# A change to a kernel

A Trainium2 kernel in raw Bass for eight cores. Each change is traced through the code before it is run; then its result is given, and at the end why.

## The inputs

From the reference program:

~~~python
D_MODEL = 1024
BATCH = 4
SEQ = 8192
DEPTH = 1
Q_BLOCK = 128
EPS = 1e-6
FOX_WIDTH = D_MODEL // 2
FOX_HEAD_DIM = 64
FOX_HEADS = FOX_WIDTH // FOX_HEAD_DIM
S5_WIDTH = D_MODEL // 2
S5_GROUP = 16
S5_GROUPS = S5_WIDTH // S5_GROUP
S5_STATE = 64
DT_MIN = 1e-3
DT_MAX = 1e-1
PROJ_SIZES = (FOX_WIDTH, FOX_WIDTH, FOX_WIDTH, FOX_HEADS, FOX_WIDTH,
              S5_WIDTH, S5_WIDTH,
              D_MODEL, D_MODEL)
PROJ_WIDTH = sum(PROJ_SIZES)
def setup_inputs(seed: int = 0) -> dict:
    key = jax.random.key(seed)
    ks = jax.random.split(key, 24)
    D, L, G, P, Cg = D_MODEL, DEPTH, S5_GROUPS, S5_STATE, S5_GROUP
    f32 = jnp.float32
    def nrm(k, shape, fan_in, s=1.0):
        return s * jax.random.normal(k, shape, f32) * fan_in ** -0.5
    x = jax.random.normal(ks[0], (BATCH, SEQ, D), f32)
    c = jax.random.normal(ks[1], (BATCH, D), f32)
    w_ada = nrm(ks[2], (L, D, 3 * D), D, 0.3)
    b_ada = 0.02 * jax.random.normal(ks[3], (L, 3 * D), f32)
    g_norm = 1.0 + 0.05 * jax.random.normal(ks[4], (L, D), f32)
    w_in = nrm(ks[5], (L, D, PROJ_WIDTH), D)
    b_f = 3.0 + 0.5 * jax.random.normal(ks[6], (L, FOX_HEADS), f32)
    n_idx = jnp.arange(P, dtype=f32)
    a_re = -0.5 + 0.01 * jax.random.normal(ks[7], (L, G, P), f32)
    a_im = jnp.broadcast_to(math.pi * n_idx, (L, G, P)) + 0.01 * jax.random.normal(ks[8], (L, G, P), f32)
    log_dt = jax.random.uniform(ks[9], (L, G), f32, math.log(DT_MIN), math.log(DT_MAX))
    b_re = nrm(ks[10], (L, G, P, Cg), 2 * Cg)
    b_im = nrm(ks[11], (L, G, P, Cg), 2 * Cg)
    c_re = nrm(ks[12], (L, G, Cg, P), 2 * P)
    c_im = nrm(ks[13], (L, G, Cg, P), 2 * P)
    d_skip = jax.random.normal(ks[14], (L, S5_WIDTH), f32)
    w_glu = nrm(ks[15], (L, S5_WIDTH, S5_WIDTH), S5_WIDTH)
    b_glu = 0.02 * jax.random.normal(ks[16], (L, S5_WIDTH), f32)
    w_up_a = nrm(ks[17], (L, FOX_WIDTH, D), FOX_WIDTH)
    w_up_b = nrm(ks[18], (L, S5_WIDTH, D), S5_WIDTH)
    w_out = nrm(ks[19], (L, D, D), D)
    g_final = 1.0 + 0.05 * jax.random.normal(ks[20], (D,), f32)
    return {"x": x, "c": c, "w_ada": w_ada, "b_ada": b_ada, "g_norm": g_norm,
            "w_in": w_in, "b_f": b_f, "a_re": a_re, "a_im": a_im, "log_dt": log_dt,
            "b_re": b_re, "b_im": b_im, "c_re": c_re, "c_im": c_im, "d_skip": d_skip,
            "w_glu": w_glu, "b_glu": b_glu, "w_up_a": w_up_a, "w_up_b": w_up_b,
            "w_out": w_out, "g_final": g_final}
~~~

## The kernel

This version passes the check below. Parts that the changes do not touch are left out, as marked.

~~~python
import math
import numpy as np
import ml_dtypes
from contextlib import ExitStack
import concourse.bass as bass
import concourse.mybir as mybir
from concourse.bass_utils import run_bass_kernel_spmd
F32 = mybir.dt.float32
BF16 = mybir.dt.bfloat16
I32 = mybir.dt.int32
AF = mybir.ActivationFunctionType
ALU = mybir.AluOpType
# ... lines 13 to 20 left out
NCH = 8
ORD = (6, 7, 5, 4, 3, 2, 1, 0)
NS = 16
# ... lines 24 to 30 left out
        self.sem = sem
# ... lines 32 to 36 left out
def build(NB=8):
    nc = bass.Bass("TRN2", target_bir_lowering=False)
    K = Ctx()
    K.nc = nc
# ... lines 41 to 44 left out
    K.x = din("x", [T, D])
    K.cT = din("cT", [128, 8])
    K.w_ada = din("w_ada", [D, 3 * D])
    K.bada_col = din("bada_col", [128, 24])
    K.bgate_rep = din("bgate_rep", [128, D])
    K.gn_col = din("gn_col", [128, 8])
    K.w_in = din("w_in", [D, PW])
    K.bf_rep = din("bf_rep", [128, 32])
    K.w_glu = din("w_glu", [512, 512])
    K.bglu_col = din("bglu_col", [128, 4])
    K.w_up_a = din("w_up_a", [512, D])
    K.w_up_b = din("w_up_b", [512, D])
    K.w_out = din("w_out", [D, D])
    K.gfin_rep = din("gfin_rep", [128, D])
    K.s5_lam = din("s5_lam", [32, 2, 2, 64])
    K.s5_ldt = din("s5_ldt", [128, 32])
    K.s5_b = din("s5_b", [128, 32, 16])
    K.s5_bs = din("s5_bs", [128, 32, 16])
    K.s5_c = din("s5_c", [512, 2, 2, 64])
    K.s5_d = din("s5_d", [128, 32])
    K.ident_b = din("ident_b", [128, 128], BF16)
    K.ident_f = din("ident_f", [128, 128])
    K.perm_in = din("perm_b", [128, 128], BF16)
    K.tri_in = din("tri_f", [128, 128])
    K.msk_in = din("msk_b", [128, 128], BF16)
    K.tmask = din("tmask", [128, 128])
    K.pid = din("pid", [128, 128])
    K.nvec = din("nvec", [128, 512])
    K.ones_in = din("ones_rows", [3, T], BF16)
    K.first_in = din("first", [128, 2])
    K.out = nc.dram_tensor("out", [T // 2, D], F32, kind="ExternalOutput").ap()
    K.hT_d = dscr("hT_d", [NCH, 128, 8, 512], BF16)
    K.K_d = dscr("K_d", [8, KR, T], BF16)
    K.Q_d = dscr("Q_d", [8, KR, T // 2], BF16)
    K.V_d = dscr("V_d", [8, 128, 64, 65], BF16)
    K.yaT_d = dscr("yaT_d", [NCH, 128, 4, 512], BF16)
    K.U_d = dscr("U_d", [2, 2, 32, 16, 8, 256], BF16)
    K.M_d = dscr("M_d", [32, 128, 10, 128], BF16)
    K.tab_d = dscr("tab_d", [32, 128, 2, 512], BF16)
    K.y_d = dscr("y_d", [8, 512, 512], BF16)
    K.wo_d = dscr("wo_d", [128, 8, D], BF16)
    with ExitStack() as es:
        K.sem = lambda name: es.enter_context(nc.semaphore(name))
        def sb(name, shape, dt=F32, stack=es):
            return stack.enter_context(nc.sbuf_tensor(name, list(shape), dt))
        def ps(name, shape, dt=F32, stack=es):
            return stack.enter_context(nc.psum_tensor(name, list(shape), dt))
        K.sb = sb
        K.ps = ps
        K.cst = sb("cst", [128, 4])
        K.id_b = sb("id_b", [128, 128], BF16)
        K.id_f = sb("id_f", [128, 128])
        K.perm = sb("perm", [128, 128], BF16)
        K.tri = sb("tri", [128, 128])
        K.msk = sb("msk", [128, 128], BF16)
        K.ones_f = sb("ones_f", [128, 128])
        K.first = sb("first_s", [128, 2])
        K.modc = sb("modc", [128, 16])
        K.acol = sb("acol", [128, 8])
        K.phi = sb("phi", [128, 32])
        K.mag16 = sb("mag16", [128, 32])
        K.w32 = sb("w32", [128, 8, 256])
        K.scr = sb("s5_scr", [128, 1280])
        K.cc = [sb(f"s5_C{i}T", [128, 32, 16]) for i in range(2)]
# ... lines 109 to 111 left out
        K.Kc = [kv[0:KR, i * 1024:(i + 1) * 1024] for i in range(NKV)]
        K.Vc = [vv[:, i * 520:(i + 1) * 520].rearrange("p (t e) -> p t e", t=8) for i in range(NKV)]
        K.Qb = [qv[i // 2][0:KR, (i % 2) * 512:(i % 2) * 512 + 512] for i in range(3)]
        K.s_kv = [K.sem(f"a_kv{i}") for i in range(NKV)]
        K.s_q = [K.sem(f"a_q{i}") for i in range(3)]
# ... lines 117 to 120 left out
NE = 25
NKV = 4
def front_plan():
    W = Ctx()
    W.blocks = []
    for s in range(NS):
        units = [(kind, s, i) for kind in ("Vu" if s == NS - 1 else "uV") for i in range(4)]
        if 1 <= s <= 4:
            units.insert(4, ("G", s, s - 1))
        units += [(kind, s, i) for kind in ("K",) + (("Q",) if s % 2 else ()) for i in range(4)]
        W.blocks.append(units)
    W.uses = [key for units in W.blocks for key in units]
    W.at = {key: i for i, key in enumerate(W.uses)}
    W.by, W.na, W.nd = {}, [], []
    a = d = 0
    turn = 0
    for key in W.uses:
        if key[0] == "G":
            W.by[key] = "D"
        elif key[1] == 0:
            W.by[key] = "A"
        else:
            W.by[key] = "AAD"[turn % 3]
            turn += 1
        a += W.by[key] == "A"
        d += W.by[key] == "D"
        W.na.append(a)
        W.nd.append(d)
    n = len(W.uses)
    W.pe, W.act, W.dve, W.sp = [[[] for _ in range(n)] for _ in range(4)]
    def first(s):
        return W.at[W.blocks[s][0]]
    squares = [None, first(0), first(1) + 3, first(2), first(3) + 1, first(3) + 13] + [first(s - 2) + 8 for s in range(6, NS)]
    turns = [None, (7, 9, 10, 11), (11, 12, 14, 15), (8, 9, 10, 11), (9, 11, 12, 14)] + [(4, 6, 7, 9)] * (NS - 5)
    for s in range(1, NS):
# ... lines 156 to 162 stand in the diff
            (W.dve if k % 2 else W.act)[t + 1].append(("turned", s, k))
    for g in range(32):
        t = 15 + (9 * g) // 2
        W.dve[t].append(("P", g))
        W.dve[t + 1].append(("Q", g))
        W.pe[t + 4].append(("m", g))
        W.act[t + 5].append(("m", g))
        W.dve[t + 5].append(("m", g))
        W.sp[t + 6].append(("m", g))
    for b in range(16):
        t = 161 + 4 * b
        W.dve[t].append(("t", b))
        W.act[t + 2].append(("t", b))
        W.sp[t + 3].append(("t", b))
    for sl in range(4):
        W.pe[sl + 10].append(("c", sl))
        W.dve[sl + 11].append(("c", sl))
    for q in range(4):
        t = W.at[("G", q + 1, q)]
        if q < 3:
            W.sp[t + 1].append(("wa", q + 1))
        t = first(5) + 12 * q
        W.sp[t - 10].append(("wi", q))
        W.dve[t].append(("wo", q))
        W.sp[t + 1].append(("wo", q))
    for ch in range(NCH):
# ... lines 189 to 196 stand in the diff
    W.sp[W.at[("K", NS - 1, 2)]].append(("first",))
    for half in range(2):
        for fc in range(4):
            W.sp[W.at[("u", 8 * half + 7, fc)] + 1].append(("u", half, fc))
    return W
def front(K):
    nc = K.nc
    pe, act, dve, pool, sp = nc.tensor, nc.scalar, nc.vector, nc.gpsimd, nc.sync
    W = front_plan()
    blocks, uses, at, by = W.blocks, W.uses, W.at, W.by
    NPF = 3
    XT = (2, 3, 0, 1)
    with ExitStack() as st:
        def sb(name, shape, dt=F32):
            return K.sb(name, shape, dt, st)
        def ps(name, shape, dt=F32):
            return K.ps(name, shape, dt, st)
        uT = sb("p_uT", [128, 4, 16, 256], BF16)
        wk = sb("wk", [128, 8, 512], BF16)
        wu = sb("wu", [128, 8, 512], BF16)
        wv = sb("wv", [128, 8, 512], BF16)
        wq = sb("wq", [128, 8, 512], BF16)
        wf = sb("wf", [128, 8, 8], BF16)
        xt = sb("p_x", [128, 4, D])
        hn = [sb(f"p_hn{i}", [128, 4, D], BF16) for i in range(2)]
        hT = [sb(f"p_hT{i}", [128, 8, 512], BF16) for i in range(2)]
        Ks = [sb(f"p_K{i}", [128, 4, 512], BF16) for i in range(2)]
        Qs = sb("p_Q", [128, 4, 512], BF16)
        Vs = [sb(f"p_V{i}", [128, 8, 4, 65], BF16) for i in range(2)]
        ss = [sb(f"p_ss{i}", [128, 4]) for i in range(2)]
        rstd = [sb(f"p_rstd{i}", [128, 4]) for i in range(2)]
        bf_s = sb("p_bf", [128, 8, 4])
        lg = [sb(f"p_lg{i}", [128, 8, 2, 4]) for i in range(2)]
        Tt = sb("p_Tt", [128, 8, 2, 4])
        PS_ = sb("p_pairs", [128, 8, 4])
# ... lines 232 to 235 left out
        R = [sb(f"p_R{i}", [64, 3, 128], BF16) for i in range(2)]
        RN = [sb(f"p_RN{i}", [64, 3, 128], BF16) for i in range(2)]
        cT_s = sb("cT_s", [128, 8])
        bada_s = sb("bada_s", [128, 24])
        gn_s = sb("gn_s", [128, 8])
        gate_bc = sb("gate_bc", [128, D])
        bg_s = sb("bg_s", [128, 256])
        w32, scr = K.w32, K.scr
        ada = [uT[:, i].rearrange("p e n -> p (e n)").bitcast(F32) for i in range(4)]
        ada += [w[:].rearrange("p k n -> p (k n)").bitcast(F32) for w in (hT[1], wq, wk)] + [w32[:].rearrange("p k n -> p (k n)")]
        mod_row = [w[0:1].rearrange("p f n -> p (f n)").bitcast(F32) for w in Ks]
        ar, ai, dt_, zr, zi = [sb("s5_" + n, [128, 32]) for n in ("ar", "ai", "dt", "zr", "zi")]
        th, sh, am1r, am1i, rl2, kr, ki, tq = [sb(f"s5_sm{i}", [128, 32]) for i in range(8)]
        smi = sb("s5_smi", [128, 32], I32)
        big = sb("s5_big", [128, 9, NE * 32])
        ZR, ZI, MAG, SN, CS, w1, w2, ALR, ALI = [big[:, i].rearrange("p (k g) -> p k g", k=NE) for i in range(9)]
        wi = gate_bc[:, 0:NE * 32].bitcast(I32).rearrange("p (k g) -> p k g", k=NE)
        CAt = big[:, 0, 0:17 * 32].rearrange("p (k g) -> p k g", k=17)
        CBt = big[:, 1, 0:17 * 32].rearrange("p (k g) -> p k g", k=17)
        big1 = big[:].rearrange("p i n -> p (i n)")
        cTrep = big1[:, 1600:2624].rearrange("p (k n) -> p k n", k=8)
        wo16 = big1[:, 1600:2624].bitcast(BF16).rearrange("p (k n) -> p k n", k=8)
        tk = big1[:, 0:1024].rearrange("p (g n) -> p g n", g=2)
        rr = big1[:, 1024:2048].rearrange("p (g n) -> p g n", g=2)
        ra = big1[:, 2048:3072].rearrange("p (g n) -> p g n", g=2)
        tcs = [big1[:, 3072 + 1024 * i:4096 + 1024 * i].bitcast(BF16).rearrange("p (g c n) -> p g c n", g=2, c=2) for i in range(2)]
        nv = sb("tab_nv", [128, 512])
        sgn = sb("s5_sgn", [128, 1])
        Bn = sb("s5_Bn", [128, 32, 16])
        Bs = sb("s5_Bs", [128, 32, 16])
        P3 = [sb(f"s5_P{i}", [128, 3, 16, 8], BF16) for i in range(2)]
        Q17 = [sb(f"s5_Q{i}", [128, 17, 16], BF16) for i in range(2)]
        c_in = scr[:, 0:1024].rearrange("p (s n) -> p s n", s=4)
        lam_in = scr[0:32, 1024:1280]
        u1, u2 = scr[:, 0:384], scr[:, 384:768]
        CrT, CiT = K.cc
        Dcol = sb("s5_Dcol", [128, 32])
# ... lines 273 to 279 stand in the diff
        pmd = ps("s5_psd", [128, 256])
        misc = ps("p_misc", [128, 512])
        pmq = pma[:, 0:256]
        prow = [PF[0][0:1], PF[1][0:1], PF[2][0:1], misc[0:1]]
        ptb = pma[:, 256:384].bitcast(BF16).rearrange("p (d q) -> p d q", d=2)
        pfg = misc[:, 0:32].rearrange("p (t h) -> p t h", t=4)
        pcum, ptot = misc[:, 32:96], misc[:, 96:160]
        pgt = misc[0:64, 160:288]
        s_idb = K.sem("f_id_b")
        s_dt = K.sem("f_s5_in_dt")
        s_fst = K.sem("f_first")
        s_cst = K.sem("f_const")
        s_s5a = K.sem("f_s5_in_lam_c")
        s_s5b = K.sem("f_s5_in_rest")
        s_cin = K.sem("f_s5_in_c")
        s_small = K.sem("f_small")
        s_ones = K.sem("f_ones")
        s_bf = K.sem("f_bf")
        s_cT = K.sem("f_cT")
        s_adw = [K.sem(f"f_ada_w{i}") for i in range(8)]
        s_ada = K.sem("f_ada")
        s_row = K.sem("f_row")
        s_g1 = K.sem("p_G_copied")
        s_col = K.sem("f_col")
        s_mod = K.sem("f_mod")
        s_tp = K.sem("f_tp")
        s_tpc = K.sem("f_tp_copied")
        s_arg = K.sem("f_act_arg")
        s_fun = K.sem("f_act_fun")
        s_crep = K.sem("f_crep")
        s_w32 = K.sem("f_w32")
        s_bg = K.sem("f_bg")
        s_gate = K.sem("f_gate_bc")
        s_wo = K.sem("f_wo_mul")
        s_wos = K.sem("f_wo_st")
        s_PQ = K.sem("f_PQ")
# ... lines 316 to 322 stand in the diff
        s_wu, s_wv, s_wk, s_wq = [K.sem("f_w" + n) for n in "uvkq"]
        s_x = [K.sem(f"p_x{i}") for i in range(4)]
        s_xq = [K.sem(f"p_x_pool{i}") for i in range(4)]
        s_sq = K.sem("p_sq")
        s_cst0 = K.sem("f_cst")
        s_sr = K.sem("p_root")
        s_rs = K.sem("p_rstd")
        s_hnp = K.sem("p_hn_pool")
        s_hnd = K.sem("p_hn_dve")
        s_tr = K.sem("p_tr")
        s_hTa = K.sem("p_hT_act")
        s_hTd = K.sem("p_hT_dve")
        s_pf = K.sem("p_pf")
        s_pfa = K.sem("p_pf_act")
        s_pfd = K.sem("p_pf_dve")
        s_one = K.sem("p_V_ones")
        s_f = K.sem("p_f")
        s_lg = K.sem("p_lg")
        s_lf = K.sem("p_lg_act")
        s_cum = K.sem("p_cum")
        s_G = K.sem("p_G")
        s_gt = K.sem("p_G_turned")
        s_R = K.sem("p_rows")
        s_rst = [K.sem(f"p_rows_st{i}") for i in range(2)]
        s_hst = K.sem("p_hT_st")
        s_kst = [K.sem(f"p_K_st{i}") for i in range(2)]
        s_vst = [K.sem(f"p_V_st{i}") for i in range(2)]
        s_qst = K.sem("p_Q_st")
        s_uh = [K.sem(f"p_u_st{i}") for i in range(4)]
        s_v = K.sem("f_dve")
        def evicted(engine, key):
            i = at[key]
            if by[key] == "A":
                engine.wait_ge(s_pfa, W.na[i])
            else:
                engine.wait_ge(s_pfd, W.nd[i])
# ... lines 359 to 364 stand in the diff
                sp.wait_ge(s_vst[i], 16 * 8)
# ... lines 366 to 380 stand in the diff
                sp.wait_ge(s_ones, 256)
                sp.wait_ge(s_wo, 4)
                sp.wait_ge(s_PQ, 64)
                sp.wait_ge(s_qst, 32 * (g + 1))
                sp.wait_ge(s_rst[0], 256 * (g // 2 + 1))
                sp.wait_ge(s_rst[1], 256 * (g // 2))
                for i in range(2):
                    sp.wait_ge(s_kst[i], 32 * NKV)
                    sp.wait_ge(s_vst[i], 16 * NKV)
                for h in range(3):
                    sp.dma_start(out=K.Qb[h], in_=K.Q_d[h, :, g * 512:(g + 1) * 512]).then_inc(K.s_q[h], 16)
                for c in range(NKV):
                    sp.dma_start(out=K.Kc[c], in_=K.K_d[0, :, c * 1024:(c + 1) * 1024]).then_inc(K.s_kv[c], 16)
                    sp.dma_start(out=K.Vc[c], in_=K.V_d[0, :, 8 * c:8 * c + 8, :]).then_inc(K.s_kv[c], 16)
            def event(key):
                kind = key[0]
                if kind == "first":
                    first_keys()
                    return
                if kind == "m":
# ... lines 401 to 407 stand in the diff
                    sp.dma_start(out=K.tab_d[2 * b:2 * b + 2].rearrange("g p c n -> p g c n"), in_=tcs[b % 2]).then_inc(s_tst[b % 2], 16)
                elif kind == "wa":
                    q = key[1]
                    sp.wait_ge(s_pf, at[("G", q, q - 1)] + 1)
                    sp.dma_start(out=w32[:], in_=K.w_ada[:, 2048 + q * 256:2048 + (q + 1) * 256].rearrange("(kc p) n -> p kc n", p=128)).then_inc(s_w32, 16)
                    sp.wait_ge(s_gate, q)
                    sp.dma_start(out=bg_s[:], in_=K.bgate_rep[:, q * 256:(q + 1) * 256]).then_inc(s_bg, 16)
                elif kind == "wi":
                    q = key[1]
                    if q == 0:
                        sp.wait_ge(s_pf, at[("G", 4, 3)] + 1)
                    else:
                        sp.wait_ge(s_wo, q)
                    sp.dma_start(out=w32[:], in_=K.w_out[:, q * 256:(q + 1) * 256].rearrange("(kc p) n -> p kc n", p=128)).then_inc(s_w32, 16)
                elif kind == "wo":
                    q = key[1]
                    sp.wait_ge(s_wo, q + 1)
# ... lines 425 to 436 stand in the diff
                    for d in range(2):
                        sp.dma_start(out=K.U_d[half, d, 8 * fc:8 * fc + 8].rearrange("g c i n -> (g c) i n"),
                                     in_=uT[:, fc, 8 * d:8 * d + 8, :]).then_inc(s_uh[fc], 16)
            sp.dma_start(out=cT_s[:], in_=K.cT).then_inc(s_cT, 16)
            sp.dma_start(out=lam_in, in_=K.s5_lam.rearrange("g a d p -> g (a d p)")).then_inc(s_s5a, 16)
            sp.dma_start(out=K.id_f[:], in_=K.ident_f).then_inc(s_s5a, 16)
            for kc in range(8):
                sp.dma_start(out=ada[kc], in_=K.w_ada[kc * 128:(kc + 1) * 128, 0:2048]).then_inc(s_adw[kc], 16)
            for dst, src in ((bada_s, K.bada_col), (gn_s, K.gn_col)):
                sp.dma_start(out=dst[:], in_=src).then_inc(s_small, 16)
            sp.dma_start(out=K.first[:], in_=K.first_in).then_inc(s_fst, 16)
            for t in XT:
                sp.wait_ge(s_hnp if t < 2 else s_hnd, t % 2 + 1)
                sp.dma_start(out=xt[:, t], in_=K.x[512 + t * 128:640 + t * 128, :]).then_inc(s_x[t], 16)
            for dst, src in ((K.tri, K.tri_in), (K.perm, K.perm_in), (K.msk, K.msk_in)):
                sp.dma_start(out=dst[:], in_=src).then_inc(s_cst, 16)
            sp.dma_start(out=c_in, in_=K.s5_c.rearrange("(s q) a d p -> q s (a d p)", q=128)).then_inc(s_cin, 16)
            sp.dma_start(out=bf_s[:], in_=K.bf_rep.rearrange("p (h t) -> p h t", h=8)).then_inc(s_bf, 16)
            for dst, src in ((Bn, K.s5_b), (Bs, K.s5_bs), (Dcol, K.s5_d), (tmask, K.tmask), (pid, K.pid), (nv, K.nvec)):
                sp.dma_start(out=dst[:], in_=src).then_inc(s_s5b, 16)
            sp.wait_ge(s_ada, 8)
            sp.dma_start(out=w32[:], in_=K.w_ada[:, 2048:2304].rearrange("(kc p) n -> p kc n", p=128)).then_inc(s_w32, 16)
            sp.dma_start(out=bg_s[:], in_=K.bgate_rep[:, 0:256]).then_inc(s_bg, 16)
            for h in range(8):
                sp.dma_start(out=K.K_d[h, 67:70, :], in_=K.ones_in).then_inc(s_ones, 16)
                sp.dma_start(out=K.Q_d[h, 64:67, :], in_=K.ones_in[:, 0:T // 2]).then_inc(s_ones, 16)
            for i in range(len(uses)):
                for key in W.sp[i]:
                    event(key)
        def pool_prog():
            def x_in(s, t):
                r0 = s * 512 + t * 128
                pool.wait_ge(s_hnp if t < 2 else s_hnd, 2 * (s - 1) + t % 2 + 1)
                pool.dma_start(out=xt[:, t], in_=K.x[r0:r0 + 128, :]).then_inc(s_xq[t], 16)
            def norm(s):
# ... lines 472 to 494 left out
            for s in range(NS):
# ... lines 496 to 507 left out
                for half in range(2):
                    pool.dma_start(out=K.K_d.rearrange("(f a) r n -> a r f n", a=2)[half, 0:64, :, s * 512:(s + 1) * 512],
                                   in_=Ks[s % 2][half * 64:half * 64 + 64]).then_inc(s_kst[s % 2], 16)
                if s % 2 == 1:
                    b = s // 2
                    both_evicted(pool, ("Q", s, 3))
                    for half in range(2):
                        pool.dma_start(out=K.Q_d.rearrange("(f a) r n -> a r f n", a=2)[half, 0:64, :, b * 512:(b + 1) * 512],
# ... lines 516 to 520 left out
        def pe_prog():
# ... lines 522 to 541 left out
            def side(key):
# ... lines 543 to 568 left out
                elif kind == "f":
                    ch = key[1]
                    pe.wait_ge(s_lf, 2 * (ch + 1))
                    lg2 = lg[ch % 2][:].rearrange("p h o t -> p (h o t)")
                    pe.matmul(pcum, lhsT=K.tri[:], rhs=lg2, start=True, stop=True)
                    pe.matmul(ptot, lhsT=K.ones_f[:], rhs=lg2, start=True, stop=True).then_inc(s_cum, 1)
                else:
                    ch = key[1]
                    pe.wait_ge(s_G, ch + 1)
# ... lines 578 to 659 left out
        def act_prog():
# ... lines 661 to 670 left out
            def root(s):
# ... lines 672 to 680 left out
                    turned_free(act, s)
                for i in range(2):
                    kc = 2 * k + i
                    mm = act.activation(out=hT[s % 2][:, kc, :], in_=turn_bank(s, k)[:, i, :], func=AF.Identity,
                                        bias=K.modc[:, kc:kc + 1], scale=K.acol[:, kc:kc + 1])
                mm.then_inc(s_hTa, 1)
            def evict(key):
                kind, s, fc = key
                p_t = PF[at[key] % NPF]
                act.wait_ge(s_pf, at[key] + 1)
                target_free(act, kind, s, fc)
                if kind == "K":
                    mm = copy(Ks[s % 2][:, fc, :], p_t[:], 1.0)
                elif kind == "Q":
                    mm = copy(Qs[:, fc, :], p_t[:], 0.125)
                elif kind == "V":
                    mm = copy(Vs[s % 2][:, :, fc, 0:64], p_t[:].rearrange("p (h e) -> p h e", h=8), 1.0)
                else:
                    o, n0 = s % 2, (s // 2) % 4 * 32
                    src = p_t[:].rearrange("p (n e) -> p e n", e=16)
                    dst = uT[:, fc, :, o * 128 + n0:o * 128 + n0 + 32]
                    if s == 0:
                        copy(dst[:, :, 0:8], src[:, :, 0:8], K.first[:, 0:1])
                        mm = copy(dst[:, :, 8:32], src[:, :, 8:32], 1.0)
                    else:
                        mm = copy(dst, src, 1.0)
                mm.then_inc(s_pfa, 1)
            def side(key):
                kind = key[0]
                if kind == "sq":
                    _, s, i = key
                    square(s, XT[i])
                    if i == 3:
                        root(s)
                elif kind == "turned":
# ... lines 716 to 731 stand in the diff
                    act.activation(out=tcs[b % 2][:, :, 1, :], in_=rr, func=AF.Sin, scale=TPI).then_inc(s_tf, 1)
                    act.wait_ge(s_ta, 2 * b + 2)
                    act.activation(out=tcs[b % 2][:, :, 0, :], in_=ra, func=AF.Sin, scale=-2 * PI, bias=K.cst[:, 2:3]).then_inc(s_tf, 1)
                else:
                    ch = key[1]
                    lg2 = lg[ch % 2][:].rearrange("p h o t -> p (h o t)")
                    act.wait_ge(s_lg, 2 * ch + 2)
                    act.activation(out=lg2, in_=lg2, func=AF.Exp, scale=-1.0).then_inc(s_lf, 1)
                    act.wait_ge(s_lf, 2 * ch + 1)
                    act.activation(out=lg2, in_=lg2, func=AF.Ln, bias=K.cst[:, 1:2], scale=1.0).then_inc(s_lf, 1)
            act.dma_start(out=dt_[:], in_=K.s5_ldt).then_inc(s_dt, 16)
            for t in XT:
                act.dma_start(out=xt[:, t], in_=K.x[t * 128:(t + 1) * 128, :]).then_inc(s_x[t], 16)
            act.dma_start(out=K.id_b[:], in_=K.ident_b).then_inc(s_idb, 16)
            act.wait_ge(s_dt, 16)
            act.activation(out=dt_[:], in_=dt_[:], func=AF.Exp).then_inc(s_fun, 1)
            act.wait_ge(s_arg, 1)
            act.activation(out=MAG, in_=ZR, func=AF.Exp).then_inc(s_fun, 1)
            act.activation(out=th[:], in_=zr[:], func=AF.Tanh, scale=0.5).then_inc(s_fun, 1)
            for t in XT:
                square(0, t)
            act.wait_ge(s_cst0, 1)
            root(0)
            act.wait_ge(s_arg, 2)
            act.activation(out=SN, in_=w1, func=AF.Sin).then_inc(s_fun, 1)
            act.wait_ge(s_arg, 3)
            act.activation(out=CS, in_=w1, func=AF.Sin).then_inc(s_fun, 1)
            act.wait_ge(s_arg, 4)
            act.activation(out=sh[:], in_=am1r[:], func=AF.Sin).then_inc(s_fun, 1)
            act.wait_ge(s_ada, 8)
            for j in range(4):
                act.activation(out=mod_row[j // 2][:, j % 2 * 512:j % 2 * 512 + 512], in_=prow[j], func=AF.Copy).then_inc(s_row, 1)
            act.wait_ge(s_mod, 1)
            turned(0, 0)
            turned(0, 2)
# ... lines 767 to 774 left out
        def dve_prog():
# ... lines 776 to 793 left out
            def root(s):
# ... lines 795 to 842 left out
            def products(k, out, a, b, fa, fb, v1, v2):
                if k >= 1:
                    dve.wait_ge(s_PQ, k)
                dve.tensor_tensor(out=v1, in0=a, in1=fa, op=ALU.mult)
                step(dve.tensor_tensor(out=v2, in0=b, in1=fb, op=ALU.mult))
                dve.tensor_tensor(out=out, in0=v1, in1=v2, op=ALU.add).then_inc(s_PQ, 1)
            def side(key):
                kind = key[0]
                if kind == "root":
                    root(key[1])
                elif kind == "turned":
                    turned(*key[1:])
                elif kind == "c":
                    sl = key[1]
                    dve.wait_ge(s_tp, 3 + sl)
                    for part, dst in enumerate((CrT, CiT)):
                        dve.tensor_copy(out=dst[:, sl * 8:(sl + 1) * 8, :],
                                        in_=(pma, pmd)[part][:, 0:128].rearrange("p (g c) -> p g c", g=8)).then_inc(s_tpc, 1)
                elif kind == "P":
                    g = key[1]
                    if g == 0:
                        dve.wait_ge(s_tpc, 10)
                        dve.wait_ge(s_s5b, 96)
                    if g >= 2:
                        dve.wait_ge(s_m, g - 1)
                    shape = [128, 3, 16, 8]
                    fa, fb = [x[:, 1:25, g].rearrange("p (b a) -> p b a", b=3).unsqueeze(2).to_broadcast(shape) for x in (ALR, ALI)]
                    a, b = [x[:, g, :].unsqueeze(1).unsqueeze(3).to_broadcast(shape) for x in (Bn, Bs)]
                    v1, v2 = [x.rearrange("p (b c a) -> p b c a", b=3, c=16) for x in (u1, u2)]
                    products(2 * g, P3[g % 2][:], a, b, fa, fb, v1, v2)
                elif kind == "Q":
                    g = key[1]
                    shape = [128, 17, 16]
                    fa, fb = [x[:, :, g].unsqueeze(2).to_broadcast(shape) for x in (CAt, CBt)]
                    a, b = [x[:, g, :].unsqueeze(1).to_broadcast(shape) for x in (CrT, CiT)]
                    v1, v2 = [x[:, 0:272].rearrange("p (a c) -> p a c", a=17) for x in (u1, u2)]
# ... lines 879 to 888 stand in the diff
                    dve.scalar_tensor_tensor(out=M_[:, 4, :], in0=pid[:], scalar=Dcol[:, g:g + 1], in1=tt[:],
                                             op0=ALU.mult, op1=ALU.add).then_inc(s_md, 1)
                elif kind == "t":
                    b = key[1]
                    if b == 0:
                        dve.wait_ge(s_wos, 64)
                    if b >= 1:
                        dve.wait_ge(s_tf, 2 * b)
                    for gg in range(2):
                        mm = dve.tensor_scalar(out=tk[:, gg, :], in0=nv[:], scalar1=K.phi[:, 2 * b + gg:2 * b + gg + 1], scalar2=MAGIC,
                                               op0=ALU.mult, op1=ALU.add)
                    step(mm)
                    step(dve.tensor_scalar(out=tk, in0=tk, scalar1=-MAGIC, scalar2=None, op0=ALU.add))
                    for gg in range(2):
                        mm = dve.scalar_tensor_tensor(out=rr[:, gg, :], in0=nv[:], scalar=K.phi[:, 2 * b + gg:2 * b + gg + 1], in1=tk[:, gg, :],
                                                      op0=ALU.mult, op1=ALU.subtract)
                    mm.then_inc(s_ta, 1)
                    dve.wait_ge(s_ta, 2 * b + 1)
                    dve.scalar_tensor_tensor(out=ra, in0=rr, scalar=-1.0, in1=rr, op0=ALU.mult, op1=ALU.max).then_inc(s_ta, 1)
                elif kind == "wo":
                    q = key[1]
                    dve.wait_ge(s_w32, 16 * (5 + q))
                    if q >= 1:
                        dve.wait_ge(s_wos, 16 * q)
                    dve.wait_ge(s_gate, 4)
                    dve.tensor_tensor(out=wo16, in0=w32[:], in1=gate_bc[:, q * 256:(q + 1) * 256].unsqueeze(1).to_broadcast([128, 8, 256]),
                                      op=ALU.mult).then_inc(s_wo, 1)
                elif kind == "f":
                    ch = key[1]
                    E_, Ep = EX[ch % 2], EX[(ch + 1) % 2]
                    dve.wait_ge(s_cum, ch + 1)
                    if ch >= 1:
                        dve.wait_ge(s_gt, ch)
                    pA = pcum.rearrange("p (h o t) -> p h o t", h=8, o=2)
                    step(dve.tensor_copy(out=Tt[:].rearrange("p h o t -> p (h o t)"), in_=ptot))
                    dve.tensor_tensor(out=PS_[:], in0=Tt[:, :, 0, :], in1=Tt[:, :, 1, :], op=ALU.add)
                    if ch == 0:
# ... lines 926 to 933 left out
                    if ch == 0:
# ... lines 935 to 937 left out
                else:
                    ch = key[1]
                    R_, N_ = R[ch % 2], RN[ch % 2]
                    dve.wait_ge(s_gt, ch + 1)
                    if ch >= 2:
                        dve.wait_ge(s_rst[ch % 2], 256 * (ch // 2))
                    dve.tensor_copy(out=g1[:], in_=pgt).then_inc(s_g1, 1)
                    dve.wait_ge(s_g1, ch + 1)
# ... lines 946 to 950 left out
                    dve.tensor_scalar(out=N_[:], in0=R_[:], scalar1=-1.0, scalar2=None, op0=ALU.mult).then_inc(s_R, 1)
# ... lines 952 to 977 left out
            root(0)
# ... lines 979 to 1019 left out
            root(1)
# ... lines 1021 to 1047 left out
def attn_tiles():
    tiles = []
    for o in range(NCH):
# ... lines 1051 to 1062 left out
def plan():
    W = Ctx()
    tiles = attn_tiles()
    W.tiles = tiles
    W.NSLOT = len(tiles) // 2
    W.first = [next(i for i, t in enumerate(tiles) if t[0] * 8 + t[1] == u) for u in range(64)]
    W.last = [W.first[u + 1] - 1 if u + 1 < 64 else len(tiles) - 1 for u in range(64)]
# ... lines 1070 to 1072 left out
    for b in range(NCH + 1):
        if b < NCH:
# ... lines 1075 to 1077 left out
        if b < NCH:
# ... lines 1079 to 1089 left out
    turned = [(W.last[8 * g + 7] // 2 + 3, [("T", g, 0), ("T", g, 1)]) for g in range(NCH)]
    due = {}
    W.units, W.bank, W.start, W.end = [], {}, {}, {}
    W.before = {}
    W.mm_at = []
# ... lines 1095 to 1143 left out
        W.end[key] = e
        W.units.append(key)
        W.bank[key] = bank
# ... lines 1147 to 1186 left out
    W.n_mm = n_mm
    dve = [e for _, e in sorted(enumerate(dve), key=lambda t: (t[1][0], t[1][1], t[0]))]
    act = [e for _, e in sorted(enumerate(act), key=lambda t: (t[1][0], t[1][1], t[0]))]
    W.end_slot = max(dve[-1][0], act[-1][0], len(n_mm)) + 1
    W.dve_at = [[k for s, _, k in dve if s == a] for a in range(W.end_slot + 1)]
    W.act_at = [[k for s, _, k in act if s == a] for a in range(W.end_slot + 1)]
    W.d1, W.dn, W.an = {}, {}, {}
    c = 0
    for _, _, key in dve:
        W.d1[key] = c + 1
        c += DVE_OPS[key[0]]
        W.dn[key] = c
    for i, (_, _, key) in enumerate(act):
        W.an[key] = i + 1
    W.pf = {key: i + 1 for i, key in enumerate(W.units)}
    return W
def stage2(K):
    nc = K.nc
    pe, act, dve, pool, sp = nc.tensor, nc.scalar, nc.vector, nc.gpsimd, nc.sync
    W = plan()
    tiles, NSLOT, first, last = W.tiles, W.NSLOT, W.first, W.last
    with ExitStack() as st:
        def sb(name, shape, dt=F32):
            return K.sb(name, shape, dt, st)
# ... lines 1211 to 1245 left out
        M = [m1[:, i * 1280:(i + 1) * 1280].rearrange("p (m q) -> p m q", m=10) for i in range(2)]
        X = [m1[:, 2560 + i * 512:2560 + (i + 1) * 512].rearrange("p (w n) -> p w n", w=2) for i in range(2)]
        t1, t2 = xj[0][:, 0:512], xj[0][:, 512:1024]
        Z, th5 = xj[1][:, 0:512], xj[1][:, 512:1024]
        xs = [xj[2][:, 0:512], xj[3][:, 0:512]]
        x2 = [xj[2][:, 512:1024], xj[3][:, 512:1024]]
        S = [ps(f"a_S{i}", [128, 1024]) for i in range(2)]
        O = [ps(f"a_O{i}", [128, 512]) for i in range(2)]
        PD = [ps(f"z_pf{i}", [128, 512]) for i in range(2)]
        banks = [PD[0][:], PD[1][:], S[0][:, 0:512], S[0][:, 512:1024], S[1][:, 0:512], S[1][:, 512:1024], O[0][:], O[1][:]]
        s_kv, s_q = K.s_kv, K.s_q
        s_qk = K.sem("a_qk")
        s_exp = K.sem("a_exp")
        s_pv = K.sem("a_pv")
        s_yst = K.sem("a_yst")
        s_pf = K.sem("z_pe")
        s_act = K.sem("z_act")
        s_dve = K.sem("z_dve")
        s_M = [K.sem(f"q_M{i}") for i in range(2)]
        s_y5 = [K.sem(f"q_st{i}") for i in range(2)]
        s_wz = K.sem("z_wz")
        s_wg = K.sem("z_wg")
        s_wu = K.sem("z_wu")
        s_wo = K.sem("z_wo")
        s_c = K.sem("z_const")
        s_bgl = K.sem("z_bgl")
        s_gf = K.sem("z_gfin")
        s_h = [K.sem(f"z_h{i}") for i in range(2)]
        s_ya = K.sem("z_ya")
        s_yb = K.sem("z_yb")
        s_x = [K.sem(f"z_x{i}") for i in range(4)]
        s_out = [K.sem(f"z_out{i}") for i in range(4)]
        pf, an, d1, dn = W.pf, W.an, W.d1, W.dn
        chunks = [(g, h, c) for g in range(NCH) for h in range(8) for c in range(ORD[g] + 1)]
        chunk_at = {key: i for i, key in enumerate(chunks)}
        chunk_last = [first[g * 8 + h] + 8 * c + 7 if c < ORD[g] else last[g * 8 + h] for g, h, c in chunks]
# ... lines 1282 to 1287 stand in the diff
                if i < NKV:
                    continue
                if c == 0 and u >= 3:
                    sp.wait_ge(s_pv, last[u - 3] + 1)
                    sp.dma_start(out=Qb[u % 3], in_=K.Q_d[h, :, ORD[g] * 512:(ORD[g] + 1) * 512]).then_inc(s_q[u % 3], 16)
                sp.wait_ge(s_pv, chunk_last[i - NKV] + 1)
                sp.dma_start(out=Kc[i % NKV], in_=K.K_d[h, :, c * 1024:(c + 1) * 1024]).then_inc(s_kv[i % NKV], 16)
                sp.dma_start(out=Vc[i % NKV], in_=K.V_d[h, :, 8 * c:8 * c + 8, :]).then_inc(s_kv[i % NKV], 16)
                if i in turned_at:
                    sp.wait_ge(s_dve, dn["T", g - 1, 1])
                    sp.dma_start(out=K.yaT_d[g - 1], in_=yaS[:]).then_inc(s_yst, 16)
            sp.wait_ge(s_dve, dn["T", NCH - 1, 1])
            sp.dma_start(out=K.yaT_d[NCH - 1], in_=yaS[:]).then_inc(s_yst, 16)
            for i in range(4):
                sp.wait_ge(s_out[i], 16 * NCH)
        def pool_prog():
            def s5_in(g):
                if g >= 2:
                    pool.wait_ge(s_pf, pf["Y", g - 2])
                    pool.wait_ge(s_dve, dn["x", g - 2])
                pool.dma_start(out=M[g % 2], in_=K.M_d[g]).then_inc(s_M[g % 2], 16)
                for half in range(2):
                    pool.dma_start(out=U[g % 2][:, :, half * 256:(half + 1) * 256], in_=K.U_d[half, :, g].rearrange("d c i n -> (c i) d n")).then_inc(s_M[g % 2], 16)
                pool.dma_start(out=tb[g % 2], in_=K.tab_d[g]).then_inc(s_M[g % 2], 16)
            def weight(dst, src, sem):
                pool.dma_start(out=dst, in_=src.rearrange("(kc p) n -> p kc n", p=128)).then_inc(sem, 16)
            def late_in(i):
                half, part = (slice(0, 512), slice(512, 1024)), (i - 6) % 2
                if i == 2:
                    pool.dma_start(out=hTb[0][:], in_=K.hT_d[ORD[0]]).then_inc(s_h[0], 16)
                elif i == 3:
                    weight(wza[:], K.w_in[:, C_ZA:C_ZA + 512], s_wz)
                elif i == 4:
                    weight(wzb[:], K.w_in[:, C_ZB:C_ZB + 512], s_wz)
                elif i == 5:
                    weight(wgl[:], K.w_glu, s_wz)
                elif i in (6, 7):
                    weight(wga[:, :, half[part]], K.w_in[:, C_GA + 512 * part:C_GA + 512 * part + 512], s_wg)
                elif i in (8, 9):
                    weight(wgb[:, :, half[part]], K.w_in[:, C_GB + 512 * part:C_GB + 512 * part + 512], s_wg)
                elif i == 10:
                    weight(wua[:], K.w_up_a, s_wu)
                elif i == 11:
                    weight(wub[:], K.w_up_b, s_wu)
                elif i == 12:
                    pool.dma_start(out=wo[:], in_=K.wo_d).then_inc(s_wo, 16)
            def x_in(b, t):
                r0 = (2 * ORD[b] + 1) * 512 + t * 128
                pool.dma_start(out=xj[t][:], in_=K.x[r0:r0 + 128, :]).then_inc(s_x[t], 16)
            def yb_in(b):
                for fc in range(4):
                    pool.dma_start(out=ybP[:, fc], in_=K.y_d[:, fc * 128:(fc + 1) * 128, ORD[b] * 64:(ORD[b] + 1) * 64].rearrange("j p n -> p j n")
                                   ).then_inc(s_yb, 16)
            K.stored_for_pool(pool)
            pool.dma_start(out=bgl[:], in_=K.bglu_col).then_inc(s_c, 16)
# ... lines 1343 to 1348 stand in the diff
                if g % 2 == 0:
                    late_in(g // 2)
                if g == 32:
                    pool.wait_ge(s_yst, 16)
                    pool.dma_start(out=yaT[:], in_=K.yaT_d[0]).then_inc(s_ya, 16)
                pool.wait_ge(s_dve, dn["yo", g - 2])
                pool.dma_start(out=K.y_d[:, (g - 2) * 16:(g - 1) * 16, :], in_=yo[g % 2][:]).then_inc(s_y5[g % 2], 16)
            for i in range(2):
                pool.wait_ge(s_y5[i], 16 * 16)
            yb_in(0)
            for t in range(4):
                x_in(0, t)
            for b in range(NCH):
                if b >= 1:
                    for t in range(4):
                        pool.wait_ge(s_dve, dn["fin", b - 1] - 3 + t)
                        n = 4 * ORD[b - 1] + t
                        pool.dma_start(out=K.out[n * 128:(n + 1) * 128, :], in_=xj[t][:]).then_inc(s_out[t], 16)
                if b + 1 < NCH:
                    if b >= 1:
                        pool.wait_ge(s_pf, pf["gb", b - 1, 7])
                    pool.dma_start(out=hTb[(b + 1) % 2][:], in_=K.hT_d[ORD[b + 1]]).then_inc(s_h[(b + 1) % 2], 16)
                    pool.wait_ge(s_dve, dn["nat", b])
                    yb_in(b + 1)
                    pool.wait_ge(s_dve, dn["za", b, 3])
                    pool.wait_ge(s_yst, 16 * (b + 2))
                    pool.dma_start(out=yaT[:], in_=K.yaT_d[b + 1]).then_inc(s_ya, 16)
                if b >= 1:
                    for t in range(4):
                        pool.wait_ge(s_out[t], 16 * b)
                        x_in(b, t)
            b = NCH - 1
            for t in range(4):
                pool.wait_ge(s_dve, dn["fin", b] - 3 + t)
                n = 4 * ORD[b] + t
                pool.dma_start(out=K.out[n * 128:(n + 1) * 128, :], in_=xj[t][:]).then_inc(s_out[t], 16)
        def pe_prog():
# ... lines 1386 to 1440 left out
            def dense():
                for key in W.units:
# ... lines 1443 to 1456 left out
                    elif kind == "Y":
                        g = key[1]
                        M_, X_ = M[g % 2], X[g % 2]
                        U_ = U[g % 2].rearrange("p d (h o n) -> p d h o n", h=2, o=2)[:, :, :, 1, :]
                        pe.matmul(p[:, 0:256], lhsT=M_[:, 4, :], rhs=U_[:, 0], start=True, stop=False)
                        yield
                        pe.matmul(p[:, 256:512], lhsT=M_[:, 5, :], rhs=U_[:, 0], start=False, stop=False)
                        yield
                        pe.matmul(p[:, 256:512], lhsT=M_[:, 4, :], rhs=U_[:, 1], start=False, stop=False)
                        yield
                        pe.wait_ge(s_dve, dn["x", g])
                        for e in range(2):
                            pe.matmul(p[:, e * 256:(e + 1) * 256], lhsT=M_[:, 6 + e, :], rhs=X_[:, 0, :], start=False, stop=False)
                            yield
                            mm = pe.matmul(p[:, e * 256:(e + 1) * 256], lhsT=M_[:, 8 + e, :], rhs=X_[:, 1, :], start=False, stop=(e == 1))
# ... lines 1472 to 1760 left out
def core_inputs(inp, b, NB=8, jc=0):
# ... lines 1762 to 1774 left out
    before, own = token_rows(jc)
    xb = np.zeros((NCH, 2, 4, 128, D), f)
    xb[:, 1] = x[own].reshape(NCH, 4, 128, D)
# ... lines 1778 to 1815 left out
~~~

## The check

Each version is built for the chip and then run in the instruction-level simulator with its race detector on. The run must end, and the outputs must be finite and agree with the reference within bounds. A version can fail by a data race, a semaphore race, a deadlock, NaN or inf, wrong values, a read of memory that it has not written, or a refusal by the build. The simulator fills memory that was never written with NaN and refuses most reads of bytes that still belong to an earlier tile.

## Change 1, to the kernel above

~~~diff
--- before.py
+++ after.py
@@ -156,7 +156,7 @@
         for i in range(4):
             W.act[squares[s] + i].append(("sq", s, i))
         if s >= 2:
-            W.dve[squares[s] + 4].append(("root", s))
+            W.dve[squares[s] + (6 if s >= 6 and s % 2 else 4)].append(("root", s))
         for k in range(4):
             t = first(s - 1) + turns[s][k]
             W.pe[t].append(("turn", s, k))
@@ -189,8 +189,9 @@
         t = W.at[("V", 2 * ch + 1, 3)]
         W.act[t + 1].append(("f", ch))
         late = 8 if ch == NCH - 1 else 10
-        W.pe[t + 4].append(("f", ch))
-        W.dve[t + 5].append(("f", ch))
+        wait = 4 if ch == NCH - 1 else 6
+        W.pe[t + wait].append(("f", ch))
+        W.dve[t + wait + 1].append(("f", ch))
         W.pe[t + late].append(("g", ch))
         W.dve[t + late + 1].append(("g", ch))
         W.sp[t + late + 2].append(("g", ch))
@@ -273,7 +274,8 @@
         tmask = sb("s5_tmask", [128, 128])
         pid = sb("s5_pid", [128, 128])
         tt = sb("s5_tt", [128, 128])
-        Mg = [sb(f"s5_M{i}", [128, 10, 128], BF16) for i in range(2)]
+        Mg = [sb(f"s5_M{i}", [128, 10, 128], BF16)[:] for i in range(2)]
+        Mg += [big1[:, 4096:4736].bitcast(BF16).rearrange("p (m q) -> p m q", m=10)]
         ptr = [ps(f"p_ptr{i}", [128, 2, 512], BF16) for i in range(2)]
         PF = [ps(f"p_pf{i}", [128, 512]) for i in range(NPF)]
         pma = ps("s5_psa", [128, 512])
@@ -316,7 +318,7 @@
         s_m = K.sem("f_m_pe")
         s_ma = K.sem("f_m_act")
         s_md = K.sem("f_m_dve")
-        s_mst = [K.sem(f"f_M_st{i}") for i in range(2)]
+        s_mst = [K.sem(f"f_M_st{i}") for i in range(3)]
         s_ta = K.sem("f_tab_arg")
         s_tf = K.sem("f_tab_fun")
         s_tst = [K.sem(f"f_tab_st{i}") for i in range(2)]
@@ -359,6 +361,13 @@
         def both_evicted(engine, key):
             engine.wait_ge(s_pfa, W.na[at[key]])
             engine.wait_ge(s_pfd, W.nd[at[key]])
+        def rows(ch):
+            sp.wait_ge(s_R, ch + 1)
+            for h in range(8):
+                sp.dma_start(out=K.K_d[h, 64:67, ch * 1024:(ch + 1) * 1024].rearrange("r (t n) -> t r n", n=128),
+                             in_=R[ch % 2][h * 8:(h + 1) * 8]).then_inc(s_rst[ch % 2], 16)
+                sp.dma_start(out=K.Q_d[h, 67:70, ch * 512:(ch + 1) * 512].rearrange("r (t n) -> t r n", n=128),
+                             in_=RN[ch % 2][h * 8 + 4:(h + 1) * 8]).then_inc(s_rst[ch % 2], 16)
         def stored_for_sp(sp):
             for i in range(2):
                 sp.wait_ge(s_kst[i], 32 * 8)
@@ -366,15 +375,21 @@
                 sp.wait_ge(s_rst[i], 16 * 16 * 4)
             sp.wait_ge(s_qst, 32 * 8)
             sp.wait_ge(s_wos, 64)
+        def rows_stored(pool):
+            for i in range(2):
+                pool.wait_ge(s_rst[i], 16 * 16 * 4)
+        K.rows_stored = rows_stored
         def stored_for_pool(pool):
+            for i in range(3):
+                pool.wait_ge(s_mst[i], 16 * len(range(i, 32, 3)))
             for i in range(2):
-                pool.wait_ge(s_mst[i], 16 * 16)
                 pool.wait_ge(s_tst[i], 16 * 8)
             for fc in range(4):
                 pool.wait_ge(s_uh[fc], 64)
             pool.wait_ge(s_hst, 16 * 8)
             pool.wait_ge(s_wos, 64)
         K.stored_for_sp, K.stored_for_pool = stored_for_sp, stored_for_pool
+        K.last_rows = lambda: rows(NCH - 1)
         def sp_prog():
             def first_keys():
                 g = ORD[0]
@@ -401,7 +416,7 @@
                     g = key[1]
                     sp.wait_ge(s_ma, g + 1)
                     sp.wait_ge(s_md, g + 1)
-                    sp.dma_start(out=K.M_d[g], in_=Mg[g % 2][:]).then_inc(s_mst[g % 2], 16)
+                    sp.dma_start(out=K.M_d[g], in_=Mg[g % 3]).then_inc(s_mst[g % 3], 16)
                 elif kind == "t":
                     b = key[1]
                     sp.wait_ge(s_tf, 2 * b + 2)
@@ -425,12 +440,8 @@
                     sp.dma_start(out=K.wo_d[:, :, q * 256:(q + 1) * 256], in_=wo16).then_inc(s_wos, 16)
                 elif kind == "g":
                     ch = key[1]
-                    sp.wait_ge(s_R, ch + 1)
-                    for h in range(8):
-                        sp.dma_start(out=K.K_d[h, 64:67, ch * 1024:(ch + 1) * 1024].rearrange("r (t n) -> t r n", n=128),
-                                     in_=R[ch % 2][h * 8:(h + 1) * 8]).then_inc(s_rst[ch % 2], 16)
-                        sp.dma_start(out=K.Q_d[h, 67:70, ch * 512:(ch + 1) * 512].rearrange("r (t n) -> t r n", n=128),
-                                     in_=RN[ch % 2][h * 8 + 4:(h + 1) * 8]).then_inc(s_rst[ch % 2], 16)
+                    if ch < NCH - 1:
+                        rows(ch)
                 else:
                     _, half, fc = key
                     both_evicted(sp, ("u", 8 * half + 7, fc))
@@ -716,16 +727,18 @@
                     turned(*key[1:])
                 elif kind == "m":
                     g = key[1]
-                    M_ = Mg[g % 2]
+                    M_ = Mg[g % 3]
                     act.wait_ge(s_m, g + 1)
-                    if g >= 2:
-                        act.wait_ge(s_mst[g % 2], 16 * (g // 2))
+                    if g >= 3:
+                        act.wait_ge(s_mst[g % 3], 16 * (g // 3))
                     copy(M_[:, 0:2, :], ptb, 1.0)
                     copy(M_[:, 2:4, 64:128], ptb[:, :, 0:64], -1.0)
                     copy(M_[:, 2:4, 0:64], ptb[:, :, 64:128], 1.0)
                     copy(M_[:, 8:10, :].rearrange("p m q -> p (m q)"), pmq, 1.0).then_inc(s_ma, 1)
                 elif kind == "t":
                     b = key[1]
+                    if b == 1:
+                        act.wait_ge(s_mst[2], 16 * len(range(2, 32, 3)))
                     if b >= 2:
                         act.wait_ge(s_tst[b % 2], 16 * (b // 2))
                     act.wait_ge(s_ta, 2 * b + 1)
@@ -879,10 +892,10 @@
                     products(2 * g + 1, Q17[g % 2][:], a, b, fa, fb, v1, v2)
                 elif kind == "m":
                     g = key[1]
-                    M_ = Mg[g % 2]
+                    M_ = Mg[g % 3]
                     dve.wait_ge(s_m, g + 1)
-                    if g >= 2:
-                        dve.wait_ge(s_mst[g % 2], 16 * (g // 2))
+                    if g >= 3:
+                        dve.wait_ge(s_mst[g % 3], 16 * (g // 3))
                     step(dve.tensor_tensor(out=tt[:], in0=pmd[:, 0:128], in1=tmask[:], op=ALU.mult))
                     dve.tensor_copy(out=M_[:, 5, :], in_=pmd[:, 128:256])
                     dve.tensor_copy(out=M_[:, 6:8, :].rearrange("p m q -> p (m q)"), in_=Q17[g % 2][:, 1:17, :].rearrange("p a c -> p (a c)"))
@@ -1282,6 +1295,7 @@
         chunk_first = [first[g * 8 + h] + 8 * c for g, h, c in chunks]
         turned_at = {next(i for i, (g, h, c) in enumerate(chunks) if g == o and chunk_first[i] >= first[8 * o] + (48 if o < NCH - 1 else 25)) for o in range(1, NCH)}
         def sp_prog():
+            K.last_rows()
             K.stored_for_sp(sp)
             for i, (g, h, c) in enumerate(chunks):
                 u = g * 8 + h
@@ -1343,6 +1357,7 @@
             s5_in(0)
             s5_in(1)
             pool.dma_start(out=gfin[:], in_=K.gfin_rep).then_inc(s_gf, 16)
+            K.rows_stored(pool)
             for g in range(2, 34):
                 if g < 32:
                     s5_in(g)
~~~

### Trace

1. Diff in order.
- DVE `root` event: slot `squares[s]+6` instead of `+4` for odd s >= 7.
- `f` events: PE `t+6`, DVE `t+7` for ch < 7; ch 7 keeps 4 and 5. `g` slots unchanged.
- `Mg`: two tensors plus a view of `big1[:, 4096:4736]`.
- `s_mst`: three semaphores.
- `rows(ch)` factored out; `rows_stored` added; `stored_for_pool` counts changed; `K.last_rows` added.
- SP `m` store, ACT and DVE `m`: `g % 3`. ACT `t`: a wait at b == 1. SP `g`: skips ch 7.
- stage2: SP calls `K.last_rows()` first; pool calls `K.rows_stored(pool)` after `gfin`.

2. Slot numbering. Blocks hold 12 units (even s) or 16 (odd s), plus four G units, 228 in all. `first(15)` = 212, V3 of s=15 is 215, and `("K",15,2)` is 222.

3. Root move. For s = 7, squares run at `first(5)+8..11` and root at `first(5)+14`. Block 5 has 16 units, so `first(6)` = `first(5)+16`, and the turns of s = 7 start at +20. Does root still precede them? Yes, for all odd s up to 15, since block s-2 is odd and has 16 units. The squares of s+1 sit at `first(s-1)+8`, +24 on the same scale, so the x reload gated by `s_hnd` has room. The turned pieces of s-1 end at +10. Even s keeps +4 because its block has only 12. At +14 the DVE has passed K and part of Q of block s-2, which need stores of s-4 only. The pool's loop order is left out, but the dependency is no later than blocks long finished.

4. `f` move. For ch < 7, t = `at[("V",2ch+1,3)]`: PE `f` t+6, DVE `f` t+7, PE `g` t+10, DVE `g` t+11. Can PE `g` block waiting for DVE `f`? PE at t+10 does `pe.wait_ge(s_G, ch + 1)`; DVE reaches t+7 needing PE units no later than about t+7, already issued. The gap of 4 between f and g is that of ch 7 (4 and 8).

5. Bank question in the same place: `pfg`, `pcum`, `ptot` and `pgt` share the `misc` bank, and the Trainium skill's PSUM page says two engines in one bank and quadrant at once collide. PE writes `pcum`/`ptot` after `s_lf >= 2(ch+1)`; the DVE reads after `s_cum`; PE writes `pgt` after `s_G`. Could a later `pfg` fall between? Units t+1..t+8 are K and Q; the next block's V starts at t+13 or later (u first). ACT's `f` at t+1 already needs `s_lg` for both halves, so `pfg` of this block is done. The `pfg` matmul lines are left out; the printed schedule puts no V unit between t and t+13, so the moved events stay inside the quiet stretch.

6. Third M buffer, place and size. 10 x 128 bf16 = 2560 bytes = 640 fp32 columns, 4096 to 4736, exact. `big` rows are 800 wide, so this is inside row 5 (4000 to 4800), `w1`. CAt ends at 544, CBt at 1344, `cTrep`/`wo16` are 1600:2624, ALR begins at 5600, and tk/rr/ra end at 3072. tcs[0] is 3072:4096 and tcs[1] is 4096:5120. Overlaps: `w1` and tcs[1].

7. `w1` against Mg[2]. The first writer is g = 2: P at slot 24, PE `m` 28, ACT and DVE `m` 29. Both engines take `wait_ge(s_m, 3)`, which follows products of `s_PQ`, which read ALR/ALI and CAt/CBt made from the prelude's SN and CS. ACT's own Sin reads of `w1` precede in its stream and are consumed before those tables exist. So the chain passes the last printed reads of `w1`; the DVE prelude that computes them is left out.

8. tcs[1] against Mg[2]. ACT at b == 1 waits `s_mst[2]` for `16 * len(range(2,32,3))` = 160 (g = 2,5,...,29, ten stores). The store for g = 29 is issued at SP slot 15+130+6 = 151; ACT `t` for b = 1 is slot 167. The SP waits before it are satisfied by earlier slots, so no cycle. Even b uses tcs[0], which Mg[2] does not touch. Odd b > 1 follows in ACT order.

9. Reuse counts. g = 3 waits `s_mst[0]` >= 16, the store of g = 0. g = 17 (slot 2): 16*5 = 80, stores 2,5,8,11,14, five. g = 31 (slot 1): 16*10 = 160, stores 1..28, ten. Only one store per semaphore is outstanding, since the next is issued after `s_ma` and `s_md` of a writer that waited. All ten sub-tiles are written: ACT 0:2, 2:4, 8:10; DVE 4, 5, 6:8. `stored_for_pool` wants 176, 176, 160: eleven, eleven, ten stores. Totals agree. The P3 and Q17 rotation still uses `g % 2` with `s_m >= g-1`, unaffected. Indexing works on APs because both tensors now end in `[:]`; the view is 3-D as well.

10. Last rows. In the old order `g` for ch 7 was SP slot 215+10 = 225, after `first_keys` at 222. Does `first_keys` need ch 7? g = 6 gives `s_rst[0] >= 1024` (ch 0,2,4,6) and `s_rst[1] >= 768` (ch 1,3,5). No. It reads K_d columns 0:4096 and Q_d block 6; ch 7 writes K_d 7168:8192 and Q_d 3584:4096. Disjoint. Later reads follow `K.stored_for_sp(sp)`, which waits both `s_rst` at 1024 after `last_rows` issued. The increments are 16 x 16 = 256 per ch, so 1024 each. The source is ordered by `s_R >= 8`.

11. Lifetime. R and RN belong to the front stack, and the DMA is now issued from stage2. Could a stage2 tile overwrite R[1] or RN[1] first? Pool writes M, U, tb 0 and 1, `bgl` and `gfin` before `rows_stored`; ACT's early exponentials may start on chunks loaded by `first_keys`. Earlier, the same reads were in flight with no `s_rst` wait on pool, ACT or DVE, only on SP; the DMA could be incomplete at the same writes. The stage2 allocations (1211 to 1245) are left out, so overlap cannot be formed. The printed lines add protection: every pool load from g = 2 on now follows `s_rst` at 1024, and SP's own loads follow `stored_for_sp`. Deadlock by that wait? It needs SP `rows(7)`, which needs only front DVE work. No cycle.

12. Weighing. No certain fault is found. Waits, counts and the aliased view agree. The riskiest new access is the ch 7 read of R/RN after the front stack closes, covered for later loads by `pool.wait_ge(s_rst[i], 16 * 16 * 4)` and for SP by `stored_for_sp`; a residual race with early stage2 writes depends on unseen layout. The riskiest alias, Mg[2] under tcs[1], is closed by the `s_mst[2]` wait at b == 1. The forecast is a pass, with a data race as the alternative.

Verdict before the run: it passes the check (chance of passing: 75 in 100).

### Result

The version passed the check.

## Why change 1 passed

A near version deadlocked:

~~~text
DeadlockException: Deadlock detected!
simulate(): machine quiescent with 5 timeline(s) still parked — deadlock:
  Core 0: PL is stuck at I-29731 (EventSemaphore): f_M_st0 (Sem145) is 176 and must be >= 256. Everything found on this core that adds to it has run; SP I-316 (DMACopy, kernel.py:418) is the last in program order.
  Core 0: DVE is stuck at I-30209 (EventSemaphore, just before kernel.py:1716): z_const (Sem212) is 0 and must be >= 16. PL I-29741 (DMACopy, kernel.py:1355) would add 16, but comes 10 instructions after I-29731, where PL is stuck.
[cut]
~~~

From that version to this one:

~~~diff
--- before.py
+++ after.py
@@ -381,6 +381,7 @@
         K.rows_stored = rows_stored
         def stored_for_pool(pool):
+            for i in range(3):
+                pool.wait_ge(s_mst[i], 16 * len(range(i, 32, 3)))
             for i in range(2):
-                pool.wait_ge(s_mst[i], 16 * 16)
                 pool.wait_ge(s_tst[i], 16 * 8)
             for fc in range(4):
~~~

The change spreads the M stores over three semaphores, so every count on them must be redone. SP issues `sp.dma_start(out=K.M_d[g], in_=Mg[g % 3]).then_inc(s_mst[g % 3], 16)` for 32 values of g: slots 0 and 1 get eleven stores each (176), slot 2 gets ten (160). `stored_for_pool` is where this could most easily have broken. It now waits `16 * len(range(i, 32, 3))`, which is 176, 176 and 160, exactly what is issued.

The near version kept `pool.wait_ge(s_mst[i], 16 * 16)`. Its run shows the effect: PL is parked because `f_M_st0` "is 176 and must be >= 256", and everything that adds to it has run. DVE's park on `z_const` follows, since the load that adds 16 sits behind that wait on PL. The rule comes from the code and the message: a wait above the total of all increments is never met.

The third buffer aliases `big1[:, 4096:4736]`, shared with `tcs[1]`. ACT's wait at `b == 1` for 160 on `s_mst[2]` covers all ten slot-2 stores before `tcs[1]` is first written. Within the loop, `16 * (g // 3)` equals the count that the `g // 3` earlier stores on that slot add, at 16 each.

On a chip. No chip run of this version is shown, and a pass in the simulator leaves that open.

The trace in hindsight. The forecast was right. Step 9 decided it: its totals 176, 176 and 160 recount correctly, and the near version's 176 against 256 is the same count left unconverted. Step 8 closed the alias (160, SP slot 151, ACT slot 167). Step 3 rested on left-out pool order, step 5 on the left-out `pfg` lines, step 7 on the left-out DVE prelude and PE lines, and step 11 on the left-out stage2 allocations. The result settles, in the simulator only, step 11's open doubt about early stage2 writes over `R` or `RN`: no race was reported.

To carry over. When a change spreads stores over a different number of buffers and semaphores, recount every wait on those semaphores, including the end-of-phase totals, against the stores each one now receives.
